# A change to a kernel

A Trainium2 kernel in Tile. Each change is traced through the code before it is run; then its result is given, and at the end why.

## The inputs

From the reference program:

~~~python
D_MODEL = 1024
BATCH = 1
SEQ = 256
DEPTH = 1
N_META = 16
D_SSD = D_MODEL
D_CONF = D_MODEL
D_MIX = D_SSD + D_CONF
SSD_HEADDIM = 64
SSD_HEADS = D_SSD // SSD_HEADDIM
SSD_GROUPS = 4
SSD_HPG = SSD_HEADS // SSD_GROUPS
SSD_STATE = 128
SSD_CONV = 4
SSD_CHUNK = 128
D_XBC = D_SSD + 2 * SSD_GROUPS * SSD_STATE
CONF_KERNEL = 31
D_IN = D_SSD + D_XBC + SSD_HEADS + 2 * D_CONF
PEER_HEADS = 8
PEER_NKEYS = 128
PEER_EXPERTS = PEER_NKEYS * PEER_NKEYS
PEER_DKEY = 256
PEER_TOPK = 16
PEER_BLOCK = 256
EPS = 1e-5
DEPTH_2 = 2
CHUNK = 64
Q_BLOCK = 128
N_MIXERS = 3
NEG_INF = -1e30
REL_BUCKETS = 32
REL_MAX_DIST = 128
REL_HEADS = 16
D_FF = 2816
A_HEADS = 8
A_HD = 64
A_VD = 2 * A_HD
B_HEADS = 16
B_Q_RANK = 256
B_KV_RANK = 256
B_VD = 64
IDX_HEADS = 8
IDX_DIM = 64
TOPK_MAX = 256
C_Q_HEADS = 16
C_KV_HEADS = 2
C_GROUP = C_Q_HEADS // C_KV_HEADS
C_HD = 64
WINDOW = 128
WINDOW_CHUNKS = -(-WINDOW // CHUNK)
C_BEHIND = WINDOW_CHUNKS * CHUNK
_drawn_inputs = setup_inputs
def setup_inputs(seed=0):
    out = dict(first_inputs(seed))
    for name, value in second_inputs(seed + 1).items():
        if name != "x":
            out[name + "_2"] = value
    return out
def setup_inputs(seed=0):
    import zlib
    import numpy as np
    out = dict(_drawn_inputs(seed))
    spreads = {}
    factors = {'ssd_D': 2.938, 'conf_ln_b': 2.92, 'b_q_norm_2': 8.0}
    for name, (base, spread) in spreads.items():
        noise = np.random.default_rng([zlib.crc32(name.encode()), seed]).standard_normal(out[name].shape)
        drawn = base * np.exp(spread * noise) if base else spread * noise
        out[name] = __import__('jax').numpy.asarray(drawn.astype(out[name].dtype))
    for name, factor in factors.items():
        out[name] = (out[name] * factor).astype(out[name].dtype)
    return out
~~~

## The kernel

This version passes the check below. Parts that the changes do not touch are left out, as marked.

~~~python
from contextlib import ExitStack, contextmanager
import numpy as np
import concourse.bass as bass
import concourse.tile as tile
from concourse import mybir
F32 = mybir.dt.float32
F32R = mybir.dt.float32r
I32 = mybir.dt.int32
U32 = mybir.dt.uint32
AF = mybir.ActivationFunctionType
ALU = mybir.AluOpType
AX = mybir.AxisListType
PSUM = bass.MemoryType.PSUM
DRAM = bass.MemoryType.DRAM
P = 128
D = 1024
KD = D // P
S = 256
M = 16
T = M + S
DFF = 2816
KF = DFF // P
NEG = -1e30
GONE = -3e38
TPC = 8
HALF = 4
RB = 3
HB = 5
CUT = 3
LAST = 4
N1 = 4
NPOOL = 7
CONV_LATER = 1200
SHARE_A = 0.7
R0 = 271
PITCH = 320
AT = 64
NPAD = 64
OPAD = 80
QPAD = 112
EPAD = 80
GPADS = (368, 496, 368, 496)
RW = 400
VEC = {}
NVEC = 0
def _vec(name, n):
    global NVEC
    VEC[name] = (NVEC, n)
    NVEC += n
# ... lines 50 to 56 left out
def _tiles(w):
    k, m = w.shape
    return w.reshape(k // P, P, m // P, P).transpose(2, 0, 1, 3).reshape(-1, P, P)
def _tiles_cut(w, at):
    t = _tiles(w)
    kt = w.shape[0] // P
    a = t[: CUT * kt].reshape(CUT, kt, P, P)
    return np.concatenate([a[:, :at].reshape(-1, P, P), a[:, at:].reshape(-1, P, P), t[CUT * kt :]], 0)
def _cols(v):
    return np.ascontiguousarray(v.reshape(-1, P).T)
def weight_tiles(a):
    w_in = a["w_in"][0]
    z, xbc, dt, ca, cg = (w_in[:, 0:1024], w_in[:, 1024:3072], w_in[:, 3072:3088], w_in[:, 3088:4112], w_in[:, 4112:])
    out = []
    def pairs(x, y):
        n = x.shape[1] // P
        tx, ty = _tiles(x), _tiles(y)
        return np.stack([tx.reshape(n, -1, P, P), ty.reshape(n, -1, P, P)], 1).reshape(-1, P, P)
    cp = pairs(ca, cg)
    out.append(cp[: 16 * N1])
    out.append(_tiles(xbc))
    pad = np.zeros((D, P), np.float32)
    pad[:, :16] = dt
# ... lines 80 to 90 left out
    for l in range(2):
# ... lines 92 to 113 left out
        out.append(_tiles(a["ffn2_wo_2"][l]))
    n = sum(len(o) for o in out)
    if n % TPC:
        out.append(np.zeros((-n % TPC, P, P), np.float32))
    al = np.concatenate(out, 0)
    return np.ascontiguousarray(al.reshape(-1, TPC, P, P).transpose(0, 2, 1, 3)).reshape(-1, P, TPC * P)
def vectors(a):
    v = np.zeros((P, NVEC), np.float32)
    def put(name, x):
        o, n = VEC[name]
        v[: x.shape[0], o : o + n] = x
# ... lines 125 to 141 left out
    put("qk0", np.tile(a["a_qk_norm_2"][0, 0], 2)[:, None])
    put("qk1", np.tile(a["a_qk_norm_2"][0, 1], 2)[:, None])
# ... lines 144 to 162 left out
def buckets():
    rel = np.arange(RW) - R0
    n = np.abs(rel)
    large = np.full(RW, 8)
    for lo in (12, 16, 23, 32, 46, 64, 91):
        large += n >= lo
    b = np.where(rel > 0, 16, 0) + np.where(n < 8, n, large)
    return (np.arange(32)[:, None] == b[None, :]).astype(np.float32)
def prepare(a):
    f = np.ascontiguousarray
    ht = np.concatenate([a["meta_tokens"], a["x"][0]], 0).T.reshape(KD, P, T).transpose(1, 0, 2)
    mt = a["meta_tokens_2"].T.reshape(KD, P, M).transpose(1, 0, 2)
    k1 = a["peer_sub_keys_1"][0].transpose(2, 0, 1)
    k2 = a["peer_sub_keys_2"][0].transpose(2, 0, 1)
    uv = a["b_w_uv_2"][0].transpose(1, 0, 2).reshape(2, P, 1024).transpose(1, 0, 2)
    return {
        "ht": f(ht), "mt2": f(mt), "wall": weight_tiles(a), "vecs": vectors(a), "cst": constants(),
        "hot": f(np.concatenate([buckets(), a["rel_bias_2"]], 1)), "keys": f(np.stack([k1, k2], 2)), "uv": f(uv),
    }
class Net:
    def __init__(self, tc, ctx, I, out, dump=None):
        self.tc, self.nc, self.I, self.out = tc, tc.nc, I, out
        self.dump = dump or (lambda name, ap: None)
        nc = self.nc
        self.per = ctx.enter_context(tc.tile_pool(name="per", bufs=1))
        self.wp = ctx.enter_context(tc.tile_pool(name="wp", bufs=1))
        self.tp = ctx.enter_context(tc.tile_pool(name="tp", bufs=1))
        self.dr = ctx.enter_context(tc.tile_pool(name="dr", bufs=1, space=DRAM))
        per = self.per
        self.vecs = per.tile([P, NVEC], F32, name="vecs")
        nc.sync.dma_start(out=self.vecs[:, :KD], in_=I["vecs"][:, :KD])
        self.cst = per.tile([P, 7 * P], F32, name="cst")
# ... lines 195 to 202 left out
        self.ones = per.tile([P, P], F32, name="ones")
        nc.vector.memset(self.ones, 1.0)
        self.eps = {}
        for e in (1e-5, 1e-6):
            t = per.tile([P, 1], F32, name="eps%d" % len(self.eps))
            nc.vector.memset(t, e)
            self.eps[e] = t
        warm = per.tile([P, 1], F32, name="warm")
        nc.scalar.activation(out=warm, in_=self.eps[1e-5], func=AF.Sqrt)
        self.h = per.tile([P, KD, T], F32, name="h")
        per.tile([P, 48], F32, name="upad")
        u = [per.tile([P, KD * PITCH], F32R, name=n) for n in ("uH", "uL")]
        per.tile([P, 80], F32, name="wpad")
# ... lines 216 to 223 left out
        self.turn = 0.0
        self.share = 0.0
        self.factor = None
        self.over = ExitStack()
        self.later = []
    def behind(self, eng):
        return self.tc.issue_after(next(i for i in reversed(self.nc.cur_bb.bb.instructions) if i.engine == eng.engine))
    def vec(self, name, i=0, n=1):
        o, _ = VEC[name]
        return self.vecs[:, o + i : o + i + n]
    def bank(self, tag="mm"):
        return self.ps.tile([P, 512], F32, name=tag, tag=tag, bufs=self.banks[tag])
    @contextmanager
    def psum(self, mm, ax, acc):
        with self.tc.tile_pool(name="ps", bufs=1, space=PSUM) as self.ps:
            self.banks = {"mm": mm, "ax": ax, "acc": acc}
            yield
    def t_(self, tag, bufs=2, n=T, dt=F32):
        return self.tp.tile([P, n], dt, name=tag, tag=tag, bufs=bufs)
    def _load(self, c):
        t = self.wp.tile([P, TPC, P], F32, name="raw", tag="raw", bufs=RB)
        self.nc.sync.dma_start(out=t.rearrange("p t m -> p (t m)"), in_=self.I["wall"][c])
        self.raw[c] = t
    def load_to(self, n):
        while self.loaded < min(n, self.nchunk):
            self._load(self.loaded)
            self.loaded += 1
    def _split(self, g):
        nc = self.nc
        w = self.raw[g // 2][:, (g % 2) * HALF : (g % 2) * HALF + HALF]
        H = self.wp.tile([P, HALF, P], F32R, name="wH", tag="wH", bufs=HB)
        L = self.wp.tile([P, HALF, P], F32R, name="wL", tag="wL", bufs=HB)
        nc.scalar.activation(out=H, in_=w, func=AF.Copy)
        self.turn += self.share
        eng = nc.vector
        if self.turn >= 1.0:
# ... lines 260 to 265 left out
    def wtile(self):
        g, i = divmod(self.pos, HALF)
        self.pos += 1
        self.load_to(g // 2 + RB)
        while self.split < min(g + HB - 1, 2 * self.nchunk) and self.split // 2 < self.loaded:
            self._split(self.split)
            self.split += 1
        self.hl.pop(g - 1, None)
        H, L = self.hl[g]
        return H[:, i], L[:, i]
    def mm3(self, ps, x, kt, a=0, b=None):
        mm = self.nc.tensor.matmul
        for k in range(a, kt if b is None else b):
            H, L = self.wtile()
            xH, xL = x(k)
            mm(ps, H, xH, start=(k == 0), stop=False)
            mm(ps, H, xL, start=False, stop=False)
            mm(ps, L, xH, start=False, stop=(k == kt - 1))
    def flush(self, all=False):
        todo, self.later = self.later, []
        for wait, f in todo:
            if wait and not all:
                self.later.append((wait - 1, f))
            else:
                f()
    def linear(self, mt, kt, x, n, evac, tags=("mm",)):
        for m in range(mt):
            ps = self.bank(tags[m % len(tags)])[:, :n]
            self.mm3(ps, x, kt)
            self.flush()
            evac(m, ps)
    def linear_cut(self, mt, kt, at, x, n, evac):
        ps = [self.bank()[:, :n] for _ in range(CUT)]
        for m in range(CUT):
            self.mm3(ps[m], x, kt, 0, at)
        for m in range(CUT):
            self.mm3(ps[m], x, kt, at, kt)
            evac(m, ps[m])
        self.linear(mt - CUT, kt, x, n, lambda m, p: evac(m + CUT, p))
    def pair(self, mt, kt, x, n, evac, second="mm"):
        for m in range(mt):
            a = self.bank()[:, :n]
            self.mm3(a, x, kt)
            b = self.bank(second)[:, :n]
            self.mm3(b, x, kt)
            self.flush()
            evac(m, a, b)
    def hilo(self, H, L, src, scale=1.0):
        nc = self.nc
        nc.scalar.activation(out=H, in_=src, func=AF.Copy, scale=scale)
        if isinstance(scale, float) and scale == 1.0:
            nc.vector.tensor_tensor(out=L, in0=src, in1=H.bitcast(F32), op=ALU.subtract)
        else:
            nc.vector.scalar_tensor_tensor(out=L, in0=src, scalar=scale, in1=H.bitcast(F32), op0=ALU.mult, op1=ALU.subtract)
    def root(self, out, src, scale, eps):
        self.nc.scalar.activation(out=out, in_=src, func=AF.Sqrt, scale=scale, bias=self.eps[eps][: src.shape[0]])
        self.nc.vector.reciprocal(out=out, in_=out)
    def head_sum(self, out, sel, sq, start, stop, wait=0):
        nc = self.nc
        n = sq.shape[-1]
        H, L = (self.bp.tile([P, n], F32R, name=t, bufs=2) for t in ("sqH", "sqL"))
        nc.scalar.activation(out=H, in_=sq, func=AF.Copy)
        nc.gpsimd.tensor_tensor(out=L, in0=sq, in1=H.bitcast(F32), op=ALU.subtract)
        def products():
            nc.tensor.matmul(out, sel, H, start=start, stop=False)
            nc.tensor.matmul(out, sel, L, start=False, stop=stop)
        self.later.append((wait, products))
    def u(self, a=0, b=T):
        if a == M and b == T:
            return lambda k: (self.vH[:, k], self.vL[:, k])
        return lambda k: (self.uH[:, k, a:b], self.uL[:, k, a:b])
    def norm_begin(self, wname, a=0, b=T):
        self.nw, self.na, self.nb = wname, a, b
        self.ssq = self.t_("ssq", 2)
    def norm_tile(self, d):
        nc, a, b = self.nc, self.na, self.nb
        src = self.h[:, d, a:b]
        self.hilo(*self.u(a, b)(d), src, self.vec(self.nw, d))
        if d == 0:
            nc.scalar.activation(out=self.ssq[:, a:b], in_=src, func=AF.Square)
        else:
            sq = self.t_("sq", 3)
            nc.scalar.activation(out=sq[:, a:b], in_=src, func=AF.Square)
            nc.gpsimd.tensor_tensor(out=self.ssq[:, a:b], in0=self.ssq[:, a:b], in1=sq[:, a:b], op=ALU.add)
    def norm_end(self, eps, r=None):
        a, b = self.na, self.nb
        ps = self.bank("ax")[:, : b - a]
        self.nc.tensor.matmul(ps, self.ones, self.ssq[:, a:b], start=True, stop=True)
        if r is None:
            r = self.t_("rstd", 2)
        self.root(r[:, a:b], ps, 1.0 / D, eps)
        return r
    def bias_scratch(self, pool):
        nc = self.nc
        row = self.dr.tile([16, RW], F32, name="brow")
        self.bdram = self.dr.tile([P, 16 * RW], F32, name="bdram")
        hot = pool.tile([P, RW + 16], F32, name="hot", tag="xa", bufs=2)
        nc.scalar.dma_start(out=hot[:32], in_=self.I["hot"])
        yield
        ps = self.bank("ax")
        nc.tensor.matmul(ps[:16, :RW], hot[:32, RW:], hot[:32, :RW], start=True, stop=True)
        vb = pool.tile([16, RW], F32, name="vb")
        nc.scalar.activation(out=vb, in_=ps[:16, :RW], func=AF.Copy)
        nc.scalar.dma_start(out=row, in_=vb)
        nc.scalar.dma_start(out=self.bdram, in_=bass.AP(tensor=row.tensor, offset=row.offset, ap=[[0, P], [1, 16 * RW]]))
    def bias_load(self, pool):
        nc = self.nc
        def view(n, q0, k, hs=slice(0, 16)):
            off = R0 - q0 + hs.start * RW
            return bass.AP(tensor=self.bdram.tensor, offset=self.bdram.offset + off, ap=[[16 * RW - 1, n], [RW, hs.stop - hs.start], [1, k]])
        self.b1 = pool.tile([P, 16, 144], F32, name="b1")
        self.b2 = pool.tile([P, 16, T], F32, name="b2")
        self.b0 = pool.tile([M, 16, M], F32, name="b0")
        def piece(m):
            if m >= 8:
                return
            hs = slice(2 * m, 2 * m + 2)
            with self.behind(nc.sync):
                if m == 0:
                    nc.sync.dma_start(out=self.b0, in_=view(M, 0, M))
                nc.sync.dma_start(out=self.b1[:, hs], in_=view(P, 16, 144, hs))
                nc.sync.dma_start(out=self.b2[:, hs], in_=view(P, 144, T, hs))
            nc.vector.memset(self.b1[0:64, hs, 80:144], NEG)
            nc.vector.memset(self.b2[0:64, hs, 208:272], NEG)
        return piece
    def mixer(self):
        nc = self.nc
        h = self.h
        with ExitStack() as ctx:
            self.share = 0.2
            self.norm_begin("norm_mix")
            for d in range(KD):
                self.norm_tile(d)
            pool = ctx.enter_context(self.tc.tile_pool(name="mx", bufs=1))
            cin = pool.tile([P, KD, 14 + T], F32, name="cin")
            nc.gpsimd.memset(cin[:, :, :14], 0.0)
            cy = pool.tile([P, KD, S], F32, name="cy")
            yH, yL = self.vH, self.vL
            xs = pool.tile([P, 16, T], F32, name="xs")
            sz = pool.tile([P, KD, S], F32, name="sz")
            NU = 2
            pool.tile([P, NPAD], F32, name="npad")
            nH = pool.tile([P, KD, PITCH], F32R, name="nH")[:, :, :T]
            nL = pool.tile([P, KD, PITCH], F32R, name="nL")[:, :, :T]
            un = lambda a=0, b=T: lambda k: (nH[:, k, a:b], nL[:, k, a:b])
            r = None
            def scaled():
                nonlocal r
                r = self.norm_end(1e-5)
                for d in range(KD):
                    t = self.t_("t", 2)
                    nc.vector.scalar_tensor_tensor(out=t, in0=h[:, d], scalar=self.vec("norm_mix", d), in1=r, op0=ALU.mult, op1=ALU.mult)
                    nc.scalar.activation(out=nH[:, d], in_=t, func=AF.Copy)
                    (nc.gpsimd if d % 2 else nc.vector).tensor_tensor(out=nL[:, d], in0=t, in1=nH[:, d].bitcast(F32), op=ALU.subtract)
            def conf0(m, a, b):
                if m == 0:
                    scaled()
                g = self.t_("g", 2)
                nc.vector.tensor_tensor(out=g, in0=b, in1=r, op=ALU.mult)
                nc.scalar.activation(out=g, in_=g, func=AF.Sigmoid)
                nc.vector.tensor_tensor(out=cin[:, m, 14:], in0=a, in1=r, op=ALU.mult)
                nc.gpsimd.tensor_tensor(out=cin[:, m, 14:], in0=cin[:, m, 14:], in1=g, op=ALU.mult)
            def conf(m, a, b):
                g = self.t_("g", 2)
                nc.scalar.activation(out=g, in_=b, func=AF.Sigmoid)
                nc.vector.tensor_tensor(out=cin[:, m, 14:], in0=a, in1=g, op=ALU.mult)
            NPE = 2
            cacc = {}
            def conv_pe(m):
                if m % 2 == 0:
                    cacc[m // 2] = self.bank("acc")
                ps = cacc[m // 2][:, m % 2 * S : m % 2 * S + S]
                for k in range(NPE):
                    dg = pool.tile([P, P], F32, name="dg", bufs=4)
                    nc.scalar.activation(out=dg, in_=self.ident, func=AF.Copy, scale=self.vec("cw_c", m * 31 + k))
                    nc.tensor.matmul(ps, dg, cin[:, m, k : k + S], start=(k == 0), stop=(k == NPE - 1))
            cp = {}
            def conv(ms):
                for k in range(NPE, 31):
                    for m in ms:
                        w = self.vec("cw_c", m * 31 + k)
                        src = cin[:, m, k : k + S]
                        acc = cacc[m // 2][:, m % 2 * S : m % 2 * S + S]
                        if k == NPE:
                            cp[m] = pool.tile([P, S], F32, name="cp", bufs=4)
                            nc.scalar.activation(out=cp[m], in_=src, func=AF.Identity, scale=w, bias=self.vec("cb_c", m))
                        elif k < NPE + NPOOL:
                            t2 = pool.tile([P, S], F32, name="t2", bufs=4)
                            nc.scalar.activation(out=t2, in_=src, func=AF.Copy, scale=w)
                            nc.gpsimd.tensor_tensor(out=cp[m], in0=cp[m], in1=t2, op=ALU.add)
                        else:
                            nc.vector.scalar_tensor_tensor(out=acc, in0=src, scalar=w, in1=acc, op0=ALU.mult, op1=ALU.add)
                for m in ms:
                    nc.vector.tensor_tensor(out=cy[:, m], in0=cacc[m // 2][:, m % 2 * S : m % 2 * S + S], in1=cp[m], op=ALU.add)
            def xbc(m, ps):
                acc = pool.tile([P, RW + 16], F32, name="xa", bufs=2)[:, :T]
                nc.scalar.activation(out=acc, in_=ps, func=AF.Identity, scale=self.vec("cw_x", 4 * m + 3), bias=self.vec("cb_x", m))
                for k in range(3):
                    n = 3 - k
                    nc.vector.scalar_tensor_tensor(out=acc[:, n:], in0=ps[:, : T - n], scalar=self.vec("cw_x", 4 * m + k), in1=acc[:, n:], op0=ALU.mult, op1=ALU.add)
                nc.scalar.activation(out=xs[:, m], in_=acc, func=AF.Silu)
            self.pair(NU, KD, self.u(), T, conf0)
            def conf1(m):
                self.pair(1, KD, un(), T, lambda _, a, b: conf(m, a, b))
                conv_pe(m)
            for m in range(NU):
                conv_pe(m)
            for m in range(NU, N1):
                conf1(m)
            with self.tc.high_priority(-CONV_LATER):
                for m in range(0, N1, 2):
                    conv((m, m + 1))
            self.share = SHARE_A
            self.linear(16, KD, un(), T, xbc)
            bs = self.bias_scratch(pool)
            next(bs)
            dt = pool.tile([16, T], F32, name="dt")
            dta = pool.tile([16, T], F32, name="dta")
            def dtf(m, ps):
                ab = pool.tile([16, T], F32, name="dab")
                nc.vector.tensor_scalar(out=dt, in0=ps[:16], scalar1=self.vec("dtb")[:16], scalar2=None, op0=ALU.add)
                nc.vector.scalar_tensor_tensor(out=ab, in0=dt, scalar=-1.0, in1=dt, op0=ALU.mult, op1=ALU.max)
                nc.scalar.activation(out=ab, in_=ab, func=AF.Exp, scale=-1.0)
                nc.scalar.activation(out=ab, in_=ab, func=AF.Ln, bias=1.0)
                nc.vector.scalar_tensor_tensor(out=dt, in0=dt, scalar=0.0, in1=ab, op0=ALU.max, op1=ALU.add)
                an = pool.tile([P, RW + 16], F32, name="an", tag="xa", bufs=2)[:16, :1]
                nc.scalar.activation(out=an, in_=self.vec("alog")[:16], func=AF.Exp)
                nc.vector.tensor_scalar(out=dta, in0=dt, scalar1=an, scalar2=-1.0, op0=ALU.mult, op1=ALU.mult)
            self.linear(1, KD, un(), T, dtf)
            def zf(m, ps):
                nc.scalar.activation(out=sz[:, m], in_=ps, func=AF.Copy)
            def z2(c):
                self.linear(2, KD, un(M, T), S, lambda m, ps: zf(m + 2 * c, ps))
            ys = pool.tile([P, KD, S], F32, name="ys")
            def gate(q):
                ds = range(4 * q, 4 * q + 4)
                for d in ds:
                    nc.vector.scalar_tensor_tensor(out=ys[:, d], in0=xs[:, d, M:], scalar=self.vec("ssd_D", d), in1=ys[:, d], op0=ALU.mult, op1=ALU.add)
                    nc.scalar.activation(out=sz[:, d], in_=sz[:, d], func=AF.Silu)
                    nc.gpsimd.tensor_tensor(out=ys[:, d], in0=ys[:, d], in1=sz[:, d], op=ALU.mult)
                ps = self.bank("ax")[:2, :S]
                for d in ds:
                    sq = self.t_("sq", 3)[:, :S]
                    nc.scalar.activation(out=sq, in_=ys[:, d], func=AF.Square)
                    i = d // 2 - 2 * q
                    nc.tensor.matmul(ps, self.band1[:, 15 - i : 17 - i], sq, start=(d == ds[0]), stop=(d == ds[-1]))
                rg = pool.tile([P, S], F32, name="rg", bufs=1)
                nc.gpsimd.memset(rg, 0.0)
                self.root(rg[:2], ps, 1.0 / 256, 1e-5)
                ps = self.bank("ax")
                for i in range(2):
                    nc.tensor.matmul(ps[:, i * S : i * S + S], self.ident[:, i : i + 1].to_broadcast([P, P]), rg, start=True, stop=True)
                for d in ds:
                    i = d // 2 - 2 * q
                    nc.vector.scalar_tensor_tensor(out=ys[:, d], in0=ys[:, d], scalar=self.vec("ssd_nw", d), in1=ps[:, i * S : i * S + S], op0=ALU.mult, op1=ALU.mult)
                    self.hilo(yH[:, d], yL[:, d], ys[:, d])
            with self.tc.tile_pool(name="sd", bufs=1) as sp:
                sd = self.ssd(sp, xs, dt, dta, ys)
                rest = [(conf1, m) for m in range(N1, 8)] + [(z2, c) for c in range(4)]
                for c, n in enumerate((2, 2, 1, 1, 0, 1, 1)):
                    next(sd, None)
                    if c == 3:
                        next(bs, None)
                    if c == 5:
                        gate(0)
                    for f, m in [rest.pop(0) for _ in range(n)]:
                        f(m)
                        if f is conf1 and m % 2:
                            with self.tc.high_priority(-CONV_LATER):
                                conv((m - 1, m))
                for _ in sd:
                    pass
                gate(1)
            pool = ctx.enter_context(self.tc.tile_pool(name="my", bufs=1))
            pool.tile([P, 64], F32, name="cpad")
            cH = pool.tile([P, KD, S], F32R, name="cH")
            cL = pool.tile([P, KD, S], F32R, name="cL")
            def layer_norm():
                mean = pool.tile([P, S], F32, name="mean")
# ... lines 545 to 549 left out
                for d in range(KD):
                    nc.vector.tensor_tensor(out=cy[:, d], in0=cy[:, d], in1=mean, op=ALU.subtract)
                    sq = self.t_("sq", 3)[:, :S]
                    nc.scalar.activation(out=sq, in_=cy[:, d], func=AF.Square)
                    nc.tensor.matmul(ps, self.ones, sq, start=(d == 0), stop=(d == KD - 1))
                rs = pool.tile([P, S], F32, name="rs")
                self.root(rs, ps, 1.0 / D, 1e-5)
                for d in range(KD):
# ... lines 558 to 560 left out
                    self.hilo(cH[:, d], cL[:, d], cy[:, d])
            self.dump("ys", ys)
            layer_norm()
            def add(m, ps):
                nc.vector.tensor_tensor(out=h[:, m, M:], in0=ps, in1=h[:, m, M:], op=ALU.add)
            self.linear_cut(8, KD, 4, lambda k: (yH[:, k], yL[:, k]), S, add)
            self.norm_begin("norm_ffn", M, T)
            def add2(m, ps):
                add(m, ps)
                self.norm_tile(m)
            self.linear(8, KD, lambda k: (cH[:, k], cL[:, k]), S, add2)
            self.dump("hA", h)
    def ssd(self, pool, xs, dt, dta, ys):
        nc = self.nc
        prev = pool.tile([P, 16, 64], F32, name="prev")
        span = ((0, M), (M, P), (M + P, P))
        V = {}
        def prep(c):
# ... lines 579 to 583 left out
            tk = pool.tile([P, 2, 16], F32, name="tk", bufs=3)
# ... lines 585 to 589 left out
            acs = pool.tile([P, 16], F32, name="acs", bufs=3)
            nc.vector.tensor_copy(out=acs[:L], in_=ps[:L, :16])
            wst = None
            if c < 2:
                wst = pool.tile([P, 16], F32, name="wst", bufs=2)
# ... lines 595 to 597 left out
            if c < 2:
# ... lines 599 to 601 left out
                bt = pool.tile([P, 4, P], F32, name="bt", bufs=2)
                nc.scalar.activation(out=bt[:L].rearrange("p g n -> p (g n)"), in_=ps[:L], func=AF.Copy)
            if c:
# ... lines 605 to 607 left out
                cb = pool.tile([P, 4, P], F32, name="cb", bufs=2)
                nc.vector.tensor_tensor(out=cb, in0=ps.rearrange("p (g l) -> p g l", l=P), in1=self.tri[:, None, :].to_broadcast([P, 4, P]), op=ALU.mult)
            V[c] = tk, acs, wst, bt, cb
        def front(c, q):
# ... lines 612 to 620 left out
            if c:
                xdt = pool.tile([P, 8, 64], F32, name="xdt", bufs=2)
                nc.vector.tensor_tensor(out=xdt, in0=v, in1=tk[:, 1, hs, None].to_broadcast([P, 8, 64]), op=ALU.mult)
            if c < 2:
                xst = pool.tile([P, 8, 64], F32, name="xst", bufs=2)
                nc.vector.tensor_tensor(out=xst[:L], in0=v, in1=wst[:L, hs, None].to_broadcast([L, 8, 64]), op=ALU.mult)
            if c:
                A = pool.tile([P, 8, P], F32, name="A", bufs=2)
                Mt = pool.tile([P, 8, P], F32, name="Mt", bufs=2)
# ... lines 630 to 639 left out
                if c < 2:
                    cd = pool.tile([P, 8], F32, name="cd", bufs=2)
# ... lines 642 to 651 left out
        def outp(c, q):
            a, L = span[c]
            xdt, xst, A, Mt, cd = V[c, q]
            ps = self.bank("acc")
            for i in range(4):
                for e in range(2):
                    hh = 2 * i + e
                    o = ps[64 * e : 64 * e + 64, i * P : (i + 1) * P]
                    nc.tensor.matmul(o, xdt[:, hh], Mt[:, hh], start=True, stop=False)
                    nc.tensor.matmul(o, prev[:, 8 * q + hh], A[:, hh], start=False, stop=True)
            nc.scalar.activation(out=ys[:, 4 * q : 4 * q + 4, a - M : a - M + L], in_=ps.rearrange("p (i l) -> p i l", l=P), func=AF.Copy)
        def state(c, q):
            L = span[c][1]
# ... lines 665 to 677 left out
        for q in range(2):
            front(0, q)
            state(0, q)
        yield
        prep(1)
        prep(2)
        front(1, 0)
        yield
        front(1, 1)
        outp(1, 0)
        state(1, 0)
        yield
        front(2, 0)
        outp(1, 1)
        state(1, 1)
        yield
        front(2, 1)
        yield
        outp(2, 0)
        yield
        outp(2, 1)
    def peer(self):
        nc = self.nc
        h = self.h
        NT = P
        with ExitStack() as ctx:
            pool = ctx.enter_context(self.tc.tile_pool(name="pr", bufs=1))
            buf = pool.tile([P, NT, S], F32, name="buf")
            hd_ = self.dr.tile([P, KD, S], F32, name="hd")
            sel = [self.t_("g", 2)[:, :S] for _ in range(2)]
            gsel = self.t_("ssq", 2)[:, :S]
            rows = lambda a, b: buf[:, a:b].rearrange("p a b -> p (a b)")
            sc = rows(112, 128).rearrange("p (t m k) -> p t m k", t=2, k=P)
            keys = rows(104, 112).rearrange("p (h w k) -> p h w k", w=2, k=P)
# ... lines 712 to 715 left out
            def carve(*shape):
                nonlocal at
                n = int(np.prod(shape))
                v = small[:, at : at + n]
                at += n
                if len(shape) == 1:
                    return v
                names = "abcd"[: len(shape)]
                return v.rearrange("p (%s) -> p %s" % (" ".join(names), " ".join(names)), **{c: k for c, k in zip(names[1:], shape[1:])})
            self.over.enter_context(self.psum(3, 1, 4))
            r = None
            def qf(m, ps):
                nonlocal r
                if r is None:
                    r = self.norm_end(1e-5)[:, M:]
                q = buf[:, 100 + m % 4]
                nc.vector.tensor_tensor(out=q, in0=ps, in1=r, op=ALU.mult)
                def scores():
                    p2 = self.bank("ax")
                    for tt in range(2):
                        nc.tensor.matmul(p2[:, tt * P : (tt + 1) * P], q[:, tt * P : (tt + 1) * P], keys[:, m // 2, m % 2], start=True, stop=True)
                    nc.scalar.activation(out=sc[:, :, m], in_=p2[:, :S].rearrange("p (t k) -> p t k", k=P), func=AF.Copy)
                self.later.append((0, scores))
            self.linear(16, KD, self.u(M), S, qf)
            nc.scalar.dma_start(out=hd_, in_=h[:, :, M:])
            for d in range(KD):
# ... lines 742 to 754 left out
            def top16(val, idx, src):
                nc.vector.max(out=val[:, :8], in_=src)
                nc.vector.max_index(out=idx[:, :8], in_max=val[:, :8], in_values=src)
                nc.vector.match_replace(out=src, in_to_replace=val[:, :8], in_values=src, imm_value=GONE)
                nc.vector.max(out=val[:, 8:], in_=src)
                nc.vector.max_index(out=idx[:, 8:], in_max=val[:, 8:], in_values=src)
            def route(tt):
                iu, tpu = ii.bitcast(U32), tpo.bitcast(U32)
                for hd in range(8):
                    for w in range(2):
                        top16(v[:, hd, w], iu[:, hd, w], sc[:, tt, 2 * hd + w])
                        yield
                nc.vector.tensor_copy(out=fi, in_=iu)
                nc.vector.tensor_scalar(out=fi[:, :, 0], in0=fi[:, :, 0], scalar1=128.0, scalar2=None, op0=ALU.mult)
                for dst, src in ((cand, v), (cidx, fi)):
                    o = 0
                    for r0, r1, n in ((0, 1, 16), (1, 2, 8), (2, 4, 5), (4, 8, 3), (8, 16, 1)):
# ... lines 772 to 776 left out
                        o += k * n
                    yield
                for hd in range(8):
                    top16(tv[:, hd], tpu[:, hd], cand[:, hd])
                    if hd % 2:
                        yield
                nc.vector.tensor_copy(out=tpf, in_=tpu)
                for q in range(8):
                    qs = slice(q, q + 1)
                    nc.vector.tensor_tensor(out=hot[:, q], in0=tpf[:, q, :, None].to_broadcast([P, 16, 54]), in1=self.iota[:, None, :54].to_broadcast([P, 16, 54]), op=ALU.is_equal)
                    nc.vector.tensor_tensor(out=hot[:, q], in0=hot[:, q], in1=cidx[:, q, None, :].to_broadcast([P, 16, 54]), op=ALU.mult)
                    yield
                    nc.vector.tensor_reduce(out=tpf[:, q], in_=hot[:, q], axis=AX.X, op=ALU.add)
                    yield
                nc.vector.tensor_tensor(out=fi[:, :, 0], in0=tv, in1=tv[:, :, 0:1].to_broadcast([P, 8, 16]), op=ALU.subtract)
                nc.scalar.activation(out=fi[:, :, 0], in_=fi[:, :, 0], func=AF.Exp)
# ... lines 793 to 803 left out
                nc.vector.tensor_copy(out=e[:, 128:256].rearrange("p (h j) -> p h j", j=16), in_=i2)
                yield
                ts = slice(tt * P, (tt + 1) * P)
                p2 = self.bank("ax")
# ... lines 808 to 812 left out
                nc.vector.tensor_copy(out=gsel[:, ts], in_=p2[:, 256:384])
                yield
            flat = h.rearrange("p d t -> p (d t)")
            oh = [flat[:, 1024 * i : 1024 * (i + 1)].rearrange("p (t w k) -> p t w k", w=2, k=P) for i in range(2)]
            def onehot(g):
                o = oh[g % 2]
                ts = slice(4 * g, 4 * g + 4)
                for i in range(2):
                    nc.vector.tensor_tensor(out=o[:, :, i], in0=self.iota[:, None, :].to_broadcast([P, 4, P]), in1=sel[i][:, ts, None].to_broadcast([P, 4, P]), op=ALU.is_equal)
                if g % 4 == 0:
                    nc.vector.tensor_tensor(out=o[:, :, 0], in0=o[:, :, 0], in1=gsel[:, ts, None].to_broadcast([P, 4, P]), op=ALU.mult)
                else:
                    for t in range(4):
                        nc.scalar.activation(out=o[:, t, 0], in_=o[:, t, 0], func=AF.Copy, scale=gsel[:, 4 * g + t : 4 * g + t + 1])
            def gates(g, R):
                o = oh[g % 2]
                ps = self.bank("acc").rearrange("p (i t) -> p i t", t=4)
                for t in range(4):
                    nc.tensor.matmul(ps[:, :, t], o[:, t, 1], o[:, t, 0], start=True, stop=True)
                ts = slice(4 * g, 4 * g + 4)
                nc.vector.tensor_tensor(out=buf[:, :R, ts], in0=ps[:, :R], in1=buf[:, :R, ts], op=ALU.mult)
                if R < NT:
                    nc.scalar.activation(out=buf[:, R:, ts], in_=ps[:, R:], func=AF.Copy)
# ... lines 836 to 839 left out
            def value(r, ps):
                n = 4 * done
                if n < S:
                    nc.scalar.activation(out=buf[:, r, n:], in_=ps[:, n:], func=AF.Gelu)
                if n:
                    t = self.t_("t", 2)
                    nc.scalar.activation(out=t[:, :n], in_=ps[:, :n], func=AF.Gelu)
                    (nc.gpsimd if r % 2 else nc.vector).tensor_tensor(out=buf[:, r, :n], in0=t[:, :n], in1=buf[:, r, :n], op=ALU.mult)
            self.share = 0.5
            for r_ in range(NT):
                self.linear(1, KD, self.u(M), S, lambda m, ps: value(r_, ps))
                pace += 1.5
                while pace >= 1:
                    pace -= 1
                    while work:
                        try:
                            next(work[0])
                            break
                        except StopIteration:
                            work.pop(0)
                if r_ >= 60:
                    assert not work
                    if pend >= 0 and done < S // 4:
                        gates(pend, r_ + 1)
                        done += 1
# ... lines 865 to 867 left out
            assert done == S // 4, done
            self.share = 0.0
            y = [self.bank("acc") for _ in range(4)]
            N0 = NT - LAST
            def act(r):
                i = r % LAST if r < N0 else LAST + r - N0
                t = self.uH[:, i, AT:], self.uL[:, i, AT:]
                self.hilo(*t, buf[:, r])
                acts[r] = t
            def add(r, d):
                H, L = self.wtile()
                o = y[d // 2][:, (d % 2) * S : (d % 2 + 1) * S]
                aH, aL = acts[r]
                for i, (a, b) in enumerate(((H, aH), (H, aL), (L, aH))):
                    nc.tensor.matmul(o, a, b, start=(r == 0 and d % 2 == 0 and i == 0), stop=(r == NT - 1 and i == 2), skip_group_check=True)
                return o
            acts = {}
            act(0)
            act(1)
            for r in range(N0):
                if r + 2 < N0:
                    act(r + 2)
                if N0 - 3 * LAST <= r < N0 and (N0 - r) % 3 == 0:
                    act(NT - (N0 - r) // 3)
                for d in range(KD):
                    add(r, d)
                if r == 4:
                    nc.scalar.dma_start(out=h[:, :, M:], in_=hd_)
                    nc.scalar.dma_start(out=h[:, :, :M], in_=self.I["mt2"])
                    w2 = pool.tile([P, KD], F32, name="w2")
# ... lines 898 to 903 left out
            def u(d):
                self.hilo(self.uH[:, d, M:T], self.uL[:, d, M:T], h[:, d, M:], w2[:, d : d + 1])
            for d in range(KD):
# ... lines 907 to 912 left out
                for t, scale in ((q[0], 1.0), (q[1], self.vec("norm_fin", d))):
                    sq = self.t_("sq", 3)[:, :S] if d else t
                    nc.scalar.activation(out=sq, in_=o, func=AF.Square, scale=scale)
                    if d:
                        nc.gpsimd.tensor_tensor(out=t, in0=t, in1=sq, op=ALU.add)
# ... lines 918 to 920 left out
            def factor():
# ... lines 922 to 930 left out
                nc.vector.tensor_tensor(out=rn[:, M:], in0=t, in1=r, op=ALU.mult)
                with self.tc.high_priority(-600):
                    for d in range(KD):
                        nc.vector.scalar_tensor_tensor(out=h[:, d, M:], in0=h[:, d, M:], scalar=self.vec("norm_fin", d), in1=r, op0=ALU.mult, op1=ALU.mult)
# ... lines 935 to 937 left out
    def ffn(self, nxt, final=False, lo=0, each=None, pad=GPADS[0]):
        nc = self.nc
        with self.tc.tile_pool(name="ff", bufs=1) as pool:
            n = T - lo
            w = 512 if n > S else S
            pool.tile([P, pad], F32, name="gpad")
            gH = pool.tile([P, KF, w], F32R, name="gH")[:, :, :n]
            gL = pool.tile([P, KF, w], F32R, name="gL")[:, :, :n]
# ... lines 946 to 963 left out
            def add(m, ps):
                nc.vector.scalar_tensor_tensor(out=self.h[:, m, lo:], in0=ps, scalar=0.5, in1=self.h[:, m, lo:], op0=ALU.mult, op1=ALU.add)
                if nxt:
                    self.norm_tile(m)
                if final:
                    nc.sync.dma_start(out=self.out[:, m], in_=self.h[:, m, M:])
            self.linear(8, KF, lambda k: (gH[:, k], gL[:, k]), n, add)
    def proj_out(self, oH, oL, nxt, lo=0):
        self.norm_begin(nxt, lo)
        def add(m, ps):
            self.nc.vector.tensor_tensor(out=self.h[:, m, lo:], in0=ps, in1=self.h[:, m, lo:], op=ALU.add)
            self.norm_tile(m)
        self.linear_cut(8, KD, 6, lambda k: (oH[:, k], oL[:, k]), T - lo, add)
    QT = ((0, M, M), (M, P, 144), (144, P, T))
    PIECES = ((0, 72), (72, 72), (144, P))
    def pieces(self, n):
        return [p for p in self.PIECES if p[0] < n]
    def token_root(self, pool, ps, nh, scale, mul):
        nc = self.nc
        ss = pool.tile([16, T], F32, name="ss", bufs=1)
        nc.vector.tensor_copy(out=ss[:nh], in_=ps)
        p2 = self.bank("ax")
        for g, (a, n, _) in enumerate(self.QT):
            nc.tensor.transpose(p2[:n, g * nh : (g + 1) * nh], ss[:nh, a : a + n], self.ident[:nh, :nh])
        rq = pool.tile([P, 3, nh], F32, name="rq", bufs=2)
# ... lines 989 to 995 left out
    def attn_a(self, nxt):
        nc = self.nc
        with ExitStack() as ctx:
            pool = ctx.enter_context(self.tc.tile_pool(name="aa", bufs=1))
            lm = pool.tile([P, 4], F32, name="lm")
# ... lines 1001 to 1007 left out
            nlam = pool.tile([P, 1], F32, name="nlam")
            nc.vector.tensor_tensor(out=nlam, in0=lm[:, 3:4], in1=lm[:, 2:3], op=ALU.subtract)
            nc.vector.tensor_scalar(out=nlam, in0=nlam, scalar1=-(0.8 - 0.6), scalar2=None, op0=ALU.add)
            w01 = pool.tile([P, 2], F32, name="w01")
            nc.vector.tensor_scalar(out=w01, in0=self.halfm, scalar1=self.vec("qk0"), scalar2=self.vec("qk1"), op0=ALU.mult, op1=ALU.mult)
            wsub = pool.tile([P, 1], F32, name="wsub")
            nc.vector.tensor_scalar(out=wsub, in0=self.vec("subln"), scalar1=0.8, scalar2=None, op0=ALU.mult)
            kz = pool.tile([P, 8, 2, T], F32, name="kz")
            qq = pool.tile([P, 8, T], F32, name="qq")
            vt = pool.tile([P, 3, 8, P], F32, name="vt")
            r = None
            pk = self.bank("acc")[:16, :T]
            def kf(m, ps):
                nonlocal r
                if r is None:
                    r = self.norm_end(1e-6)
                nc.vector.tensor_tensor(out=kz[:, m, 0], in0=ps, in1=r, op=ALU.mult)
                sq = self.t_("sq", 3)
                nc.scalar.activation(out=sq, in_=kz[:, m, 0], func=AF.Square)
                self.head_sum(pk, self.bands[:, 1, 14 - 2 * m : 30 - 2 * m], sq, m == 0, m == 7, 0)
            self.linear(8, KD, self.u(), T, kf)
            rk = pool.tile([P, T], F32, name="rk")
            nc.gpsimd.memset(rk, 0.0)
            self.later.append((0, lambda: self.root(rk[:16], pk, 1.0 / 64, 1e-6)))
            def kscale(m):
                p2 = self.bank("ax")[:, :T]
                for i in range(2):
                    nc.tensor.matmul(p2[64 * i : 64 * i + 64], self.ident[:, 2 * m + i : 2 * m + i + 1].to_broadcast([P, 64]), rk, start=True, stop=True)
                for i in (1, 0):
                    nc.vector.scalar_tensor_tensor(out=kz[:, m, i], in0=kz[:, m, 0], scalar=w01[:, i : i + 1], in1=p2, op0=ALU.mult, op1=ALU.mult)
            pq = self.bank("acc")[:16, :T]
            def qf(m, ps):
                if m:
                    kscale(m - 1)
                nc.vector.tensor_tensor(out=qq[:, m], in0=ps, in1=r, op=ALU.mult)
                sq = self.t_("sq", 3)
                nc.scalar.activation(out=sq, in_=qq[:, m], func=AF.Square)
                self.head_sum(pq, self.bands[:, 1, 14 - 2 * m : 30 - 2 * m], sq, m == 0, m == 7, 0)
            self.linear(8, KD, self.u(), T, qf)
            def vf(m, ps):
                t = self.t_("g", 2)
                nc.vector.tensor_tensor(out=t, in0=ps, in1=r, op=ALU.mult)
                p2 = self.bank("ax")
                for i, (ka, kn) in enumerate(self.PIECES):
                    nc.tensor.transpose(p2[:kn, i * P : (i + 1) * P], t[:, ka : ka + kn], self.ident)
                nc.scalar.activation(out=vt[:72, 0:2, m], in_=p2[:72, :256].rearrange("p (i e) -> p i e", e=P), func=AF.Copy)
                nc.scalar.activation(out=vt[:, 2, m], in_=p2[:, 256:384], func=AF.Copy)
# ... lines 1055 to 1057 left out
            pool.tile([P, OPAD], F32, name="opad")
            oH = pool.tile([P, 8, PITCH], F32R, name="oH")[:, :, :T]
            oL = pool.tile([P, 8, PITCH], F32R, name="oL")[:, :, :T]
            def tail(items):
                on = [pool.tile([P, 4, P], F32, name="on", bufs=4) for _ in items]
                so = pool.tile([P, 3, 4], F32, name="so", bufs=2)
# ... lines 1064 to 1078 left out
            def meta(h0):
                po[0] = self.bank()
                for i in range(4):
                    nc.tensor.matmul(po[0][:M, i * P : (i + 1) * P], pt0[:, h0 + i], vt[:M, 0, h0 + i], start=True, stop=True)
            po = {}
            def logits(g, hd):
                a, n, nk = self.QT[g]
                bt = self.b1 if g == 1 else self.b2
                lg = pool.tile([P, 2, T], F32, name="lg", bufs=4)
                for m in range(2):
                    ps = self.bank()
                    nc.tensor.matmul(ps[:, :nk], qq[:, hd, a : a + n], kz[:, hd, m, :nk], start=True, stop=True)
                    nc.vector.scalar_tensor_tensor(out=lg[:, m, :nk], in0=ps[:, :nk], scalar=rq[:, g, 2 * hd + m : 2 * hd + m + 1], in1=bt[:, 8 * m + hd, :nk], op0=ALU.mult, op1=ALU.add)
                return lg
            def attend(g, hd, lg):
# ... lines 1094 to 1097 left out
                st = pool.tile([P, 2, 2], F32, name="st", bufs=4)
# ... lines 1099 to 1108 left out
                pt = pool.tile([P, 3, P], F32, name="pt", bufs=2)
# ... lines 1110 to 1133 left out
    def meta_p(self, pool, qq, kz, rq, nlam):
        nc = self.nc
        ps = self.bank()
# ... lines 1137 to 1140 left out
        lg = pool.tile([M, 16, M], F32, name="lg0")
        st = pool.tile([M, 2, 16], F32, name="st0")
# ... lines 1143 to 1159 left out
        pt = pool.tile([M, 8, M], F32, name="pt0")
        nc.scalar.activation(out=pt.rearrange("p h k -> p (h k)"), in_=p2[:M, :128], func=AF.Copy)
        return pt
    def attn_b(self, nxt):
        nc = self.nc
        with ExitStack() as ctx:
            pool = ctx.enter_context(self.tc.tile_pool(name="ab", bufs=1))
            uv = pool.tile([P, 2048], F32, name="uv")
            nc.scalar.dma_start(out=uv, in_=self.I["uv"])
            ckv = pool.tile([P, 2, T], F32, name="ckv")
            cq = pool.tile([P, 2, T], F32, name="cq")
            pool.tile([P, QPAD], F32, name="qpad")
            qH = pool.tile([P, 2, PITCH], F32R, name="qH")[:, :, :T]
            qL = pool.tile([P, 2, PITCH], F32R, name="qL")[:, :, :T]
            kix = pool.tile([P, 2, T], F32, name="kix")
            wix = pool.tile([8, T], F32, name="wix")
            qi = pool.tile([P, 4, T], F32, name="qi")
            vt = pool.tile([P, 3, 1024], F32, name="vt")
            pool.tile([P, EPAD], F32, name="epad")
            oH = pool.tile([P, 8, S], F32R, name="oH")
            oL = pool.tile([P, 8, S], F32R, name="oL")
# ... lines 1181 to 1220 left out
            wt = pool.tile([P, 2, 8], F32, name="wt")
# ... lines 1222 to 1226 left out
            def qif(m, ps):
                nc.scalar.activation(out=qi[:, m], in_=ps, func=AF.Copy)
# ... lines 1229 to 1231 left out
            for g in (1, 2):
                a, n, nk = self.QT[g]
                sc = pool.tile([P, T], F32, name="sc", bufs=1)
# ... lines 1235 to 1244 left out
                wk = pool.tile([P, T], F32, name="wk", bufs=2)
                m8 = pool.tile([P, 8], F32, name="m8", bufs=2)
# ... lines 1247 to 1260 left out
            def query(hd):
                if hd % 8 == 0:
                    pqs[hd // 8] = self.bank("acc")[:8, :T]
                t = pool.tile([P, 2, T], F32, name="qa", bufs=10 + QS)
                qa[hd] = t
                sqs = []
                def qaf(m, ps):
                    nc.scalar.activation(out=t[:, m], in_=ps, func=AF.Copy, scale=self.vec("q_norm", m))
                    sq = self.t_("sq", 3)
                    nc.scalar.activation(out=sq, in_=ps, func=AF.Square)
                    sqs.append(sq)
# ... lines 1272 to 1275 left out
            QS = 2
# ... lines 1277 to 1284 left out
            def logits(g, hh, rq):
                a, n, nk = self.QT[g]
                bt = self.b1 if g == 1 else self.b2
                ps = self.bank()
                for k in range(2):
                    nc.tensor.matmul(ps[:, :nk], qa[hh][:, k, a : a + n], ckv[:, k, :nk], start=(k == 0), stop=(k == 1))
                lg = pool.tile([P, T], F32, name="lg", bufs=4)
                nc.vector.scalar_tensor_tensor(out=lg[:, :nk], in0=ps[:, :nk], scalar=rq[:, g, hh % 8 : hh % 8 + 1], in1=bt[:, hh, :nk], op0=ALU.mult, op1=ALU.add)
                return lg
            def attend(g, hh, lg, po):
# ... lines 1295 to 1297 left out
                st = pool.tile([P, 2], F32, name="st", bufs=6)
# ... lines 1299 to 1305 left out
                pt = pool.tile([P, 3, P], F32, name="pt", bufs=3)
# ... lines 1307 to 1335 left out
    def second(self):
        self.share = 0.0
        with self.tc.tile_pool(name="bp", bufs=1) as bp:
            self.bp = bp
            self.bands = bp.tile([P, 2, 32], F32R, name="bands")
# ... lines 1341 to 1356 left out
def first_weights():
    return 8 * 16 + 16 * 8 + 8 + 64 + 64 + 64 + 128 + 2 * 1024
def build(tc, I, out, dump=None, start=None, stop=None):
    with ExitStack() as ctx:
# ... lines 1361 to 1369 left out
        if start == "C":
            with net.psum(4, 2, 2), tc.tile_pool(name="bs", bufs=1) as bs:
# ... lines 1372 to 1389 left out
def kernel(**inputs):
    import concourse.bacc as _bacc
    from concourse.bass_utils import run_bass_kernel_spmd as _run
    data = prepare({k: np.asarray(v) for k, v in inputs.items()})
    nc = _bacc.Bacc("TRN2", target_bir_lowering=False, num_devices=1)
    arrays, aps = {}, {}
    for name, a in data.items():
        arrays[f"in_{name}_dram"] = a
        aps[name] = nc.dram_tensor(f"in_{name}_dram", a.shape, mybir.dt.from_np(a.dtype), kind="ExternalInput").ap()
    out = nc.dram_tensor("out_0_dram", (P, KD, S), F32, kind="ExternalOutput").ap()
# ... lines 1400 to 1405 left out
~~~

## The check

Each version is built for the chip and then run in the instruction-level simulator with its race detector on. The run must end, and the outputs must be finite and agree with the reference within bounds. A version can fail by a data race, a semaphore race, a deadlock, NaN or inf, wrong values, a read of memory that it has not written, or a refusal by the build. The simulator fills memory that was never written with NaN and refuses most reads of bytes that still belong to an earlier tile. Tile gives a tile its slot at its first write; tiles of one tag take their slots in the order in which the code first writes them, while other ready work may be reordered; a deadlock over slots is found when the kernel is built.

## Change 1, to the kernel above

~~~diff
--- before.py
+++ after.py
@@ -467,16 +467,17 @@
             self.pair(NU, KD, self.u(), T, conf0)
             def conf1(m):
                 self.pair(1, KD, un(), T, lambda _, a, b: conf(m, a, b))
-                conv_pe(m)
+                self.later.append((0, lambda: conv_pe(m)))
             for m in range(NU):
-                conv_pe(m)
+                self.later.append((0, lambda m=m: conv_pe(m)))
             for m in range(NU, N1):
                 conf1(m)
+            self.share = SHARE_A
+            self.linear(1, KD, un(), T, xbc)
             with self.tc.high_priority(-CONV_LATER):
                 for m in range(0, N1, 2):
                     conv((m, m + 1))
-            self.share = SHARE_A
-            self.linear(16, KD, un(), T, xbc)
+            self.linear(15, KD, un(), T, lambda m, ps: xbc(m + 1, ps))
             bs = self.bias_scratch(pool)
             next(bs)
             dt = pool.tile([16, T], F32, name="dt")
@@ -499,19 +500,22 @@
             ys = pool.tile([P, KD, S], F32, name="ys")
             def gate(q):
                 ds = range(4 * q, 4 * q + 4)
+                sqs = []
                 for d in ds:
                     nc.vector.scalar_tensor_tensor(out=ys[:, d], in0=xs[:, d, M:], scalar=self.vec("ssd_D", d), in1=ys[:, d], op0=ALU.mult, op1=ALU.add)
                     nc.scalar.activation(out=sz[:, d], in_=sz[:, d], func=AF.Silu)
                     nc.gpsimd.tensor_tensor(out=ys[:, d], in0=ys[:, d], in1=sz[:, d], op=ALU.mult)
+                    sqs.append(pool.tile([P, S], F32, name="t2", bufs=4))
+                    nc.scalar.activation(out=sqs[-1], in_=ys[:, d], func=AF.Square)
+                yield
                 ps = self.bank("ax")[:2, :S]
-                for d in ds:
-                    sq = self.t_("sq", 3)[:, :S]
-                    nc.scalar.activation(out=sq, in_=ys[:, d], func=AF.Square)
+                for d, sq in zip(ds, sqs):
                     i = d // 2 - 2 * q
                     nc.tensor.matmul(ps, self.band1[:, 15 - i : 17 - i], sq, start=(d == ds[0]), stop=(d == ds[-1]))
                 rg = pool.tile([P, S], F32, name="rg", bufs=1)
                 nc.gpsimd.memset(rg, 0.0)
                 self.root(rg[:2], ps, 1.0 / 256, 1e-5)
+                yield
                 ps = self.bank("ax")
                 for i in range(2):
                     nc.tensor.matmul(ps[:, i * S : i * S + S], self.ident[:, i : i + 1].to_broadcast([P, P]), rg, start=True, stop=True)
@@ -522,20 +526,34 @@
             with self.tc.tile_pool(name="sd", bufs=1) as sp:
                 sd = self.ssd(sp, xs, dt, dta, ys)
                 rest = [(conf1, m) for m in range(N1, 8)] + [(z2, c) for c in range(4)]
-                for c, n in enumerate((2, 2, 1, 1, 0, 1, 1)):
+                gs = [gate(0), gate(1)]
+                due = []
+                def run(n):
+                    for f, m in [rest.pop(0) for _ in range(n)]:
+                        f(m)
+                        for ms in due:
+                            with self.tc.high_priority(-CONV_LATER):
+                                conv(ms)
+                        due.clear()
+                        if f is conf1 and m % 2:
+                            due.append((m - 1, m))
+                run(1)
+                for c, n in enumerate((1, 2, 1, 1, 0, 1)):
                     next(sd, None)
                     if c == 3:
                         next(bs, None)
                     if c == 5:
-                        gate(0)
-                    for f, m in [rest.pop(0) for _ in range(n)]:
-                        f(m)
-                        if f is conf1 and m % 2:
-                            with self.tc.high_priority(-CONV_LATER):
-                                conv((m - 1, m))
+                        next(gs[0])
+                    run(n)
+                next(sd, None)
+                next(gs[0])
                 for _ in sd:
                     pass
-                gate(1)
+                next(gs[1])
+                next(gs[0], None)
+                run(len(rest))
+                next(gs[1])
+                next(gs[1], None)
             pool = ctx.enter_context(self.tc.tile_pool(name="my", bufs=1))
             pool.tile([P, 64], F32, name="cpad")
             cH = pool.tile([P, KD, S], F32R, name="cH")
~~~

### Trace

1. The diff, hunk by hunk.
 - Hunk 1a: `conv_pe(m)` no longer runs at once. It goes into `self.later` with wait 0, for m = 0, 1 and inside `conf1`. It touches `cin`, tag `dg` (4 slots) and PSUM tag `acc`.
 - Hunk 1b: `self.share = SHARE_A` and one xbc column now stand before the first convs. The other 15 follow with `xbc(m + 1, ps)`. This touches `xs`, tag `xa` and `cw_x`/`cb_x`.
 - Hunk 2: `gate` becomes a generator with two yields. Its squares move from tag `sq` to tag `t2` (4 slots). It touches `ys`, `sz`, `rg` and the `ax` banks.
 - Hunk 3: the driver loop becomes `run`, `due` and `gs`. The per-step counts become `run(1)`, then (1, 2, 1, 1, 0, 1), then `run(len(rest))`. `conv(ms)` is delayed by one item.

2. Deferred `conv_pe`: is the right m bound, and is `cin[:, m]` written before it is read? The loop lambda has `m=m`, and the one in `conf1` closes over that call's own parameter, so both bindings hold. `pair` runs both `mm3` calls, then `self.flush()`, then `evac`. After `self.pair(NU, ...)`, `cin` 0 and 1 are written and the list holds conv_pe(0) and conv_pe(1). conf1(2) flushes both, evacuates column 2 and appends conv_pe(2). conf1(3) flushes conv_pe(2) and appends conv_pe(3). Each call is created after its own evacuation, so the data precedes the read.

3. First convs: does `conv((2, 3))` find `cacc[1]` complete? `self.linear(1, KD, un(), T, xbc)` flushes conv_pe(3) before its evacuation, and the convs come after that linear. `cacc[0]` and `cacc[1]` are then filled in all four halves. Closed by `self.flush()` in `linear`.

4. The xbc split: the first call covers m = 0. The second passes m = 0..14 as 1..14 and last 15, so `xs[:, 0..15]` is written once each. Weight tiles are consumed as before: cp for 4 columns, 16 xbc columns, then dt. The order matches.

5. PSUM halves: `start=(k == 0)` in conv_pe(5) clears the written-bits of the whole bank, as the Trainium skill's PSUM page states for the first matmul of a group. By then the two matmuls of conv_pe(4) on the other half are already issued, and only VectorE adds follow there. No open group loses its bits. The number of `acc` banks for the mixer is set in `build`, in lines left out, so the slot total for that tag is not formed here.

6. The driver by hand. `rest` is `[(conf1, 4), (conf1, 5), (conf1, 6), (conf1, 7), (z2, 0), (z2, 1), (z2, 2), (z2, 3)]`, eight items.
 - `run(1)`: conf1(4).
 - c = 0, n = 1: conf1(5) flushes conv_pe(4); due = [(4, 5)].
 - c = 1, n = 2: conf1(6) flushes conv_pe(5), then conv((4, 5)). conf1(7) flushes conv_pe(6); due = [(6, 7)].
 - c = 2, n = 1: z2(0) flushes conv_pe(7), then conv((6, 7)).
 - c = 3, n = 1: z2(1). c = 4, n = 0. c = 5, n = 1: z2(2).
 That is 1 + 6 = 7 items; z2(3) remains. The old counts (2, 2, 1, 1, 0, 1, 1) sum to 8, so z2(3) used to precede `gate(1)`. Both due pairs find their banks filled.

7. The ssd generator: its yields follow the code for chunk 0, front(1, 0), state(1, 0), state(1, 1), front(2, 1) and outp(2, 0). Six `next(sd, None)` calls in the loop reach the yield after `outp(2, 0)`, which fills `ys` 0..3 for the last chunk. `next(gs[0])` at c = 5 comes after that. The seventh call runs `outp(2, 1)`, before `next(gs[1])`. So `ys` is complete for both gates.

8. `sz` for gate(0): its first phase reads `sz[:, d]` for d = 0..3. `zf(m + 2 * c, ps)` gives 0 and 1 from z2(0) at c = 2, and 2 and 3 from z2(1) at c = 3. All four are written before c = 5.

9. `sz` for gate(1): who writes 4..7 before its first phase? z2(2) at c = 5 writes 4 and 5. The tail is, in order:
 - `next(sd, None)`
 - `next(gs[0])`
 - `for _ in sd`
 - `next(gs[1])`
 - `next(gs[0], None)`
 - `run(len(rest))`
 The body up to the first yield of gate(1) runs at `next(gs[1])`, with ds = range(4, 8). At d = 6 it issues `nc.scalar.activation(out=sz[:, d], in_=sz[:, d], func=AF.Silu)`, and the same at d = 7. The only other writer of those two planes is `zf` from z2(3), which is traced only inside `run(len(rest))`, two lines later.

10. Could reordering put z2(3) first? The read of `sz[:, 6]` is traced before the write, and both name the same tile. Tile therefore records the later `zf` write as one that must wait for the earlier access, so no legal schedule feeds z2(3) into this Silu. Could an earlier writer exist? `sz = pool.tile([P, KD, S], F32, name="sz")` is a fresh tile of pool `mx`. It has its slot from its first write, but the printed lines contain no memset and no other store to `sz`. Planes 6 and 7 are therefore unwritten when Silu reads them, on every schedule.

11. What follows: `nc.gpsimd.tensor_tensor(out=ys[:, d], in0=ys[:, d], in1=sz[:, d], op=ALU.mult)` takes that value into `ys` 6 and 7. From there it reaches the square, the group matmul, `rg` and the output. The later z2(3) store into `sz` is never read.

12. Tag `t2`: four squares stay live across a yield in a four-slot tag. Can that lock? The last conv that writes `t2`, conv((6, 7)), is traced at c = 2, before gate(0) at c = 5. gate(0)'s matmuls, which free the four slots, are traced at the second `next(gs[0])`, before gate(1) takes four more. Low priority on conv((6, 7)) delays gate(0), but nothing in the printed conv waits for gate(0). No cycle appears. The tile shape [P, S] matches the existing users.

13. `rg` with one slot: gate(0) reads it in its third phase, at `next(gs[0], None)`. gate(1) clears it only at its second `next(gs[1])`, later in the code. The name `pool` is rebound to "my" only after every generator phase has run.

14. Weighing: the deferred convolutions, the xbc split and the slot use close. The unwritten read of `sz[:, 6]` and `sz[:, 7]` in step 9 is certain and comes ahead of any output. The build has no evident cause to refuse it, since the tile itself is placed and partly written. The forecast is a failure on a read of memory never written; NaN is the consequence that could be reported in its place.

Verdict before the run: it reads memory that it has not written, or goes out of bounds (chance of passing: 3 in 100).

### Result

The version read memory that it had not written, or went out of bounds.

~~~text
RuntimeError: Attempt to read data for sbuf tensor sz_143 (id: 29) accessed memory that's uninitialized
~~~

## Trying a fix

Step 9 found this: the message's `sz_143` is the tile `sz` whose planes 6 and 7 `gate(1)` reads too early. The repair must trace z2(3) before the first `next(gs[1])`; moving `run(len(rest))` there keeps the split gates and deferred convolutions.

~~~diff
--- before.py
+++ after.py
@@ -550,7 +550,7 @@
                 for _ in sd:
                     pass
+                run(len(rest))
                 next(gs[1])
                 next(gs[0], None)
-                run(len(rest))
                 next(gs[1])
                 next(gs[1], None)
~~~

`zf` now writes planes 6 and 7 before the Silu of `gate(1)`, so that read depends on the store. No tile or weight column is added, and z2(3) remains the last weight user of the block. The third phase of `gate(0)` still reads `rg` before `gate(1)` clears it, and `t2` still frees its four squares first. The remaining risk is a second fault in the left-out bank counts, which seems small. Chance of passing: 88 in 100.

The patched version passed the check.

The run confirms that tracing z2(3) before `gate(1)` removes the refused read; the patched version was not run on a chip. The patch cures the fault. It gives up having z2(3) traced behind the first phase of `gate(1)` and the third phase of `gate(0)`, and keeps the split gates and deferred convolutions. The count 0 at c = 4 could be 1 instead, which would also bring z2(3) before the tail.

## Why change 1 failed

The deciding rule is the check's stated refusal of reads of unwritten memory: the producer of each plane must be traced before the instruction that reads it. Before the change, one `gate(1)` call after the whole driver loop protected the Silu. A chip would be harmed (not run): by the code, `ys` planes 6 and 7 would be multiplied by the Silu of whatever the bytes held.

The trace in hindsight. The forecast was right, and step 9 decided it by setting the driver's tail against the planes that each gate phase reads. The patched order leaves the `t2` and `rg` sequences of steps 12 and 13 intact. Step 5 leaves the `acc` bank count to lines of `build` that are left out. The pass of the patched version settles in the check the doubts about the deferred `conv_pe`, the split xbc and the `t2` slots, which it keeps. The trace named no second fault, and the run showed none.

To carry over. When a work list is redistributed around a generator's phases, count the items each call consumes and check that every plane a phase reads has its producer traced before the instruction that reads it.
